# A change to a kernel

A Trainium2 kernel in raw Bass. Each change is traced through the code before it is run; then its result is given, and at the end why.

## The inputs

From the reference program:

~~~python
D_MODEL = 1024
BATCH = 1
SEQ = 1024
DEPTH = 1
PLE_DIM = 256
N_HEADS = 16
N_KV_HEADS = 2
HEAD_DIM = 64
GROUP = N_HEADS // N_KV_HEADS
ATTN_WIDTH = N_HEADS * HEAD_DIM
KV_WIDTH = N_KV_HEADS * HEAD_DIM
CONV_WIDTH = D_MODEL
CONV_KERNEL = 31
WINDOW = 128
BLOCK = 128
ROPE_DIM = HEAD_DIM // 4
ROPE_THETA = 500000.0
N_BRANCH = 2
EPS = 1e-6
MAX_POS_OFFSET = 1024
COL_SIZES = (CONV_WIDTH, CONV_WIDTH, CONV_WIDTH,
             ATTN_WIDTH, KV_WIDTH, KV_WIDTH, ATTN_WIDTH,
             D_MODEL, D_MODEL)
IN_WIDTH = sum(COL_SIZES)
kernel_name = "hybrid_conformer_conv_swa_sink_gated_merge"
_drawn_inputs = setup_inputs
def setup_inputs(seed: int = 0) -> dict:
    key = jax.random.key(seed)
    ks = jax.random.split(key, 20)
    f32 = jnp.float32
    x = jax.random.normal(ks[0], (BATCH, SEQ, D_MODEL), f32)
    p = jax.random.normal(ks[1], (DEPTH, BATCH, SEQ, PLE_DIM), f32)
    offsets = jax.random.randint(ks[2], (BATCH, 1), 0, MAX_POS_OFFSET, dtype=jnp.int32)
    positions = offsets + jnp.arange(SEQ, dtype=jnp.int32)[None, :]
    w_in = jax.random.normal(ks[3], (DEPTH, D_MODEL, IN_WIDTH), f32) * D_MODEL ** -0.5
    ln_pre = 1.0 + 0.05 * jax.random.normal(ks[4], (DEPTH, D_MODEL), f32)
    ln_post = 1.0 + 0.05 * jax.random.normal(ks[5], (DEPTH, D_MODEL), f32)
    w_dw = jax.random.normal(ks[6], (DEPTH, CONV_KERNEL, CONV_WIDTH), f32) * CONV_KERNEL ** -0.5
    b_dw = 0.02 * jax.random.normal(ks[7], (DEPTH, CONV_WIDTH), f32)
    conv_ln_g = 1.0 + 0.05 * jax.random.normal(ks[8], (DEPTH, CONV_WIDTH), f32)
    conv_ln_b = 0.02 * jax.random.normal(ks[9], (DEPTH, CONV_WIDTH), f32)
    w_pw = jax.random.normal(ks[10], (DEPTH, CONV_WIDTH, CONV_WIDTH), f32) * CONV_WIDTH ** -0.5
    sinks = 0.5 * jax.random.normal(ks[11], (DEPTH, N_HEADS), f32)
    w_br_conv = jax.random.normal(ks[12], (DEPTH, CONV_WIDTH, D_MODEL), f32) * CONV_WIDTH ** -0.5
    w_br_attn = jax.random.normal(ks[13], (DEPTH, ATTN_WIDTH, D_MODEL), f32) * ATTN_WIDTH ** -0.5
    w_out = jax.random.normal(ks[14], (DEPTH, D_MODEL, D_MODEL), f32) * D_MODEL ** -0.5
    w_ple_gate = jax.random.normal(ks[15], (DEPTH, D_MODEL, D_MODEL), f32) * D_MODEL ** -0.5
    w_ple_proj = jax.random.normal(ks[16], (DEPTH, PLE_DIM, D_MODEL), f32) * PLE_DIM ** -0.5
    return {"x": x, "p": p, "positions": positions, "w_in": w_in, "ln_pre": ln_pre,
            "ln_post": ln_post, "w_dw": w_dw, "b_dw": b_dw, "conv_ln_g": conv_ln_g,
            "conv_ln_b": conv_ln_b, "w_pw": w_pw, "sinks": sinks, "w_br_conv": w_br_conv,
            "w_br_attn": w_br_attn, "w_out": w_out, "w_ple_gate": w_ple_gate,
            "w_ple_proj": w_ple_proj}
def setup_inputs(seed=0):
    import zlib
    import numpy as np
    out = dict(_drawn_inputs(seed))
    spreads = {}
    factors = {'conv_ln_b': 4.323, 'sinks': 8.0}
    for name, (base, spread) in spreads.items():
        noise = np.random.default_rng([zlib.crc32(name.encode()), seed]).standard_normal(out[name].shape)
        drawn = base * np.exp(spread * noise) if base else spread * noise
        out[name] = __import__('jax').numpy.asarray(drawn.astype(out[name].dtype))
    for name, factor in factors.items():
        out[name] = (out[name] * factor).astype(out[name].dtype)
    return out
~~~

## The kernel

This version passes the check below. Parts that the changes do not touch are left out, as marked.

~~~python
from contextlib import ExitStack
import concourse.bass as bass
from concourse import mybir
F32 = mybir.dt.float32
F32R = mybir.dt.float32r
I32 = mybir.dt.int32
U32 = mybir.dt.uint32
ALU = mybir.AluOpType
ACT = mybir.ActivationFunctionType
AX_X = mybir.AxisListType.X
P = 128
D = 1024
S = 1024
KT = D // P
HALF = 512
PLE_KT = 2
TAPS = 31
PAD = TAPS - 1
HEADS = 16
NB = S // P
HD = 64
SUB = 32
EPS = 1e-6
SCALE = HD ** -0.5
ROT = 16
LAST_PARTS = (slice(0, 128), slice(128, 256), slice(256, 512), slice(512, 768), slice(768, 1024))
NEG = -3.0e38
MAGIC = 12582912.0
TWO_PI = (6.28125, 0.0019350051879882812, 3.0199159819567e-07)
A0 = 0
K_TILE, V_TILE = 32, 33
Q0 = 34
C0 = 42
D0 = 50
E0 = 58
F0 = 66
G0 = 74
H0 = 82
I0 = 98
TILES = 114
WTILES = 98
PLE_STEPS = 2
FIRST = 4 * P
WARM_UP = 12
PLE_FREES = (1, 1, 1, 3, 1, 1, 2, 1)
COL = {name: 8 * j for j, name in enumerate(("ln_pre", "ln_post", "ln_g", "ln_b", "b_dw"))}
COL_TAPS = 40
COL_INV = COL_TAPS + KT * TAPS
COL_SGN = COL_INV + 1
NCOL = COL_SGN + 1
def build(nc, dram):
    with ExitStack() as ctx:
        def sem(name):
            return ctx.enter_context(nc.semaphore(name))
        KB = 1024
        start = (nc.sbuf_base + 31) // 32 * 32
        RA, RB, RC, RD, RE = (start + 32 * KB * j for j in range(5))
        W = start + 160 * KB
        G = W + 24 * KB
        def at(name, shape, dt, offset):
            return nc.alloc_sbuf_tensor_at(name, [P] + shape, dt, offset=offset)
# ... lines 62 to 97 left out
        wout = at("wout", [KT, S], F32, RC)
        x1_hi = at("x1_hi", [KT, S], F32R, RE)
        x1_lo = at("x1_lo", [KT, S], F32R, RD)
        result = at("result", [KT, S], F32, RA)
        ple_all = at("ple_all", [KT, S], F32, RB)
        w_raw = at("w_raw", [2, KT * P], F32, W)
        w_hi = at("w_hi", [2, KT * P], F32R, W + 8 * KB)
        w_lo = at("w_lo", [2, KT * P], F32R, W + 16 * KB)
# ... lines 106 to 136 left out
        psg = ctx.enter_context(nc.psum_tensor("psg", [P, 2, S], F32))
        psb = ctx.enter_context(nc.psum_tensor("psb", [P, 4, HALF], F32))
# ... lines 139 to 152 left out
        w_lo_ready = sem("w_lo_ready")
        tile_done = sem("tile_done")
        ps_free = [sem("ps_free0"), sem("ps_free1")]
# ... lines 156 to 191 left out
        diag_lo_ready = sem("diag_lo_ready")
        centred = sem("centred")
        packed = [sem(f"packed{n}") for n in range(2)]
        unpacked = [sem(f"unpacked{n}") for n in range(2)]
        last_roped = sem("last_roped")
        rope_done = sem("rope_done")
        k_dup = sem("k_dup")
        v_turned = sem("v_turned")
        v_ready = sem("v_ready")
        scores_done = sem("scores_done")
        scores_read = sem("scores_read")
        prev_used = sem("prev_used")
        max_ready = sem("max_ready")
        exp_done = sem("exp_done")
        probs_ready = sem("probs_ready")
        turned = sem("turned")
        pt_masked = sem("pt_masked")
        pt_copied = sem("pt_copied")
        pv_done = sem("pv_done")
        o_ready = sem("o_ready")
        ln_scaled = sem("ln_scaled")
        ln_tanh = sem("ln_tanh")
        ln_full = sem("ln_full")
        out_ready = [sem("out_ready0"), sem("out_ready1")]
        stored = sem("stored")
        XT, XR, PT, WALL, COLS, CONST, POS, SINKS, OUT = (dram[n] for n in (
            "xT", "x_rows", "pT", "weights", "cols", "masks", "positions", "sinks_b", "outT"))
        GATES, PLE = dram["gates"], dram["ple"]
        banks01 = psb[:, 0:2, :].rearrange("p b s -> p (b s)")
        def score_banks(jp):
            return psb[:, 2 * jp:2 * jp + 2, :].rearrange("p b (h k) -> p (b h) k", h=2)
        psg_banks = psg[:].rearrange("p slot (b c) -> p (slot b) c", b=2)
        QUARTER = HALF // 2
        LAST_P = 2 * NB - 1
        def gate_bank(p):
            return psg_banks[:, 3 * (p % 2), :]
        def bank_pair(p):
            return slice(2, 4) if p % 2 or p > LAST_P else slice(0, 2)
        def whole_bank(p):
            return 2 if p % 2 == 0 else 1
        def turn_place(p, side, jp):
            if p == LAST_P:
                return 2 + side, jp * QUARTER
            if side == 0:
                return whole_bank(p), jp * QUARTER
            return bank_pair(p).start + jp, 0
        def four(g, jp):
            return slice(8 * g + 4 * jp, 8 * g + 4 * jp + 4)
        def col(name, k):
            return cols[:, k + COL[name]:k + COL[name] + 1]
        class Chain:
            def __init__(self, eng, s):
                self.eng, self.s, self.base, self.n = eng, s, 0, 0
            def step(self, ins):
                ins.then_inc(self.s, 1)
                self.n += 1
            def wait(self):
                self.eng.wait_ge(self.s, self.base + self.n)
            def enter(self, i, per, first=0):
                self.before, self.per = self.base + self.n, per
                self.base, self.n = (i - first) * per + self.before, 0
            def leave(self, times):
                assert self.n == self.per, (self.n, self.per)
                self.base, self.n = self.before + self.per * times, 0
        def pack_of(j):
            return (0, j + 1) if j < 3 else (1, j - 3)
        def ple_slot(t):
            return (0, 1, None, 0, 1, None, 1, None)[t]
        def ple_freed(t):
            slot = ple_slot(t)
            return ple_free if slot is None else ps_free[slot]
        P_PARTS = [(k, slice(h * HALF, (h + 1) * HALF)) for k in range(PLE_KT) for h in range(2)]
        def x1_beside(m):
            return ((), (0, 1), (2,), (3,), (4,), (5,), (6,), (7,))[m]
        def ple_beside(m):
            return ((), (0,), (1,), (2,), (3,), (4,), (5,), (6, 7))[m]
        def early_gates(m):
            return (2 * m, 2 * m + 1) if m < KT // 2 else ()
        def norm_beside(m):
            return ((0,), (1, 2), (3,), (4, 5), (6,), (7,), (), ())[m]
        block = ctx.enter_context(nc.Block())
        @block.sync
        def _(sp):
            def load_weights(step, slot, need=None):
                if need is not None:
                    sp.wait_ge(w_lo_ready, need)
                sp.dma_start(w_raw[:, slot, :], WALL[:, step, :]).then_inc(w_loaded[slot], 16)
            def spill_ple(t):
                sp.wait_ge(ple_freed(t), (1, 1, 1, 4, 2, 2, 4, 3)[t])
                sp.dma_start(PLE[:, t, :], ple_out[:, t, :]).then_inc(ple_spilled[t], 16)
# ... lines 282 to 307 left out
            def load_tile(t):
                load_weights(t + PLE_STEPS, t % 2, t + 1)
            def pack(j):
                n, c = pack_of(j)
                sp.wait_ge(ps_free[j % 2], (Q0 + j) // 2 + 5)
                for par in range(2):
                    sp.dma_start(packs[n][32 * c + 16 * par:32 * c + 16 * par + ROT, :],
                                 qo[par * HD:par * HD + ROT, j, :]).then_inc(packed[n], 16)
            def unpack(n):
                sp.wait_ge(rope_done, n + 1)
                for j in range(3 * n, 3 * n + 3):
                    c = pack_of(j)[1]
                    for par in range(2):
                        sp.dma_start(qo[par * HD:par * HD + ROT, j, :],
                                     packs[n][32 * c + 16 * par:32 * c + 16 * par + ROT, :]).then_inc(unpacked[n], 16)
# ... lines 323 to 335 left out
            unpack(0)
            for g in range(2):
                for half in range(2):
                    sp.dma_start(kdup[half * HD:half * HD + ROT, g, :], packs[0][ROT * g:ROT * g + ROT, :]).then_inc(k_dup, 16)
            sp.wait_ge(unpacked[0], 96)
            sp.wait_ge(k_dup, 128)
            for j in range(3, 6):
                pack(j)
                load_tile(Q0 + 4 + j)
            unpack(1)
            with sp.Fori(C0 // 2 + 1, H0 // 2) as i:
                for j in range(2):
                    load_weights(i * 2 + (PLE_STEPS + j), j, i * 2 + (j + 1))
            for first, tiles in ((H0, H0), (H0 + KT, H0), (I0, H0 + KT), (I0 + KT, H0 + KT)):
                with sp.Fori(0, KT // 2) as i:
                    for j in range(2):
                        load_weights(i * 2 + (tiles + PLE_STEPS + j), j, i * 2 + (first + j + 1))
            def store(h, m):
                sp.wait_ge(out_ready[h], m + 1)
                sp.dma_start(OUT[:, m, h * HALF:(h + 1) * HALF],
                             result[:, m, h * HALF:(h + 1) * HALF]).then_inc(stored, 16)
            for m in range(KT):
                for early in early_gates(m):
                    store(0, early)
                store(1, m)
            sp.wait_ge(stored, 16 * 2 * KT)
        @block.tensor
        def _(pe):
            def product(slot, rhs_hi, rhs_lo, ready=None, kts=KT, wslot=0, wk=0, halves=(0, 1), beside=None):
                for k in range(kts):
                    if beside is not None:
                        beside(k)
                    if ready is not None:
                        pe.wait_ge(lo_ready, ready + k + 1)
                    passes = ((w_hi, rhs_hi), (w_lo, rhs_hi), (w_hi, rhs_lo))
                    for n, (w, r) in enumerate(passes):
                        for h in halves:
                            mm = nc.tensor.matmul(psg[:, slot, h * HALF:(h + 1) * HALF],
                                                  w[:, wslot, (wk + k) * P:(wk + k + 1) * P],
                                                  r[:, k, h * HALF:(h + 1) * HALF],
                                                  start=(k == 0 and n == 0), stop=(k == kts - 1 and n == 2))
                mm.then_inc(tile_done, 1)
            def first_pair():
                order = [(slot, k) for k in range(KT - 3) for slot in range(2)]
                order += [(slot, k) for slot in range(2) for k in range(KT - 3, KT)]
                for slot, k in order:
                    passes = ((w_hi, h_hi), (w_lo, h_hi), (w_hi, h_lo))
                    if (slot, k) == (1, 0):
                        passes = ((w_hi, h_hi), (w_hi, h_lo), (w_lo, h_hi))
                    if k == 0:
                        pe.wait_ge(w_hi_ready, PLE_STEPS + 1 + slot)
                        pe.wait_ge(ps_free[slot], KT // 2)
                    if slot == 0:
                        pe.wait_ge(hi_ready, k + 1)
                    for n, (w, r) in enumerate(passes):
                        if k == 0 and w is w_lo:
                            pe.wait_ge(w_lo_ready, PLE_STEPS + 1 + slot)
                        if slot == 0 and r is h_lo:
                            pe.wait_ge(lo_ready, k + 1)
# ... lines 395 to 398 left out
                    if k == KT - 1:
                        mm.then_inc(tile_done, 1)
            def tile(a2, j, rhs_hi, rhs_lo, ready=None, halves=(0, 1), beside=None):
                pe.wait_ge(w_lo_ready, a2 * 2 + (j + PLE_STEPS + 1))
                pe.wait_ge(ps_free[j], a2 + 4)
                product(j, rhs_hi, rhs_lo, ready, wslot=j, halves=halves, beside=beside)
            def pairs(first, last, rhs_hi, rhs_lo, ready=None, halves=(0, 1)):
                with pe.Fori(first // 2, last // 2) as i:
                    tile(i, 0, rhs_hi, rhs_lo, ready, halves)
                    tile(i, 1, rhs_hi, rhs_lo, None, halves)
            def late_pair(first, rhs_hi, rhs_lo, ready, half):
# ... lines 410 to 412 left out
                for slot, k in order:
                    if k == 0:
                        pe.wait_ge(w_lo_ready, first + slot + PLE_STEPS + 1)
                        pe.wait_ge(ps_free[slot], first // 2 + 4)
                    if slot == 0:
# ... lines 418 to 421 left out
                    if k == KT - 1:
                        mm.then_inc(tile_done, 1)
            def norm_pair(first, rhs_hi, rhs_lo, ready, half, h):
                blocks = (range(NB // 2), range(NB // 2, NB))[h]
                def sum_squares(k):
                    if k == 6:
                        mean_square(sq_used, (h + 1) * KT, blocks)
                def roots(k):
                    if k == 3:
                        broadcast((h + 4,), (h,), diag_hi, diag_hi[:, NB // 2:])
                tile(first // 2, 0, rhs_hi, rhs_lo, ready, (half,), sum_squares)
                tile(first // 2, 1, rhs_hi, rhs_lo, None, (half,), roots)
            def mean_square(ready, count, blocks=range(NB), bank=2):
                pe.wait_ge(ready, count)
                for c in blocks:
                    mm = nc.tensor.matmul(psb[:, bank, c:c + 1], sums[:, c * P:(c + 1) * P], ones[:, 0:1].bitcast(F32),
                                          start=True, stop=True)
                mm.then_inc(msq_done, 1)
            def broadcast(counts, banks=(0, 1), hi=diag_hi, lo=diag_lo):
                for h, (n, bank) in enumerate(zip(counts, banks)):
                    for part, (source, ready) in enumerate(((hi, diag_ready), (lo, diag_lo_ready))):
                        pe.wait_ge(ready, n)
                        dg = source[:].rearrange("p c q -> p (c q)")
                        mm = nc.tensor.matmul(psb[:, bank, :], ones[:], dg[:, h * HALF:(h + 1) * HALF],
                                              start=(part == 0), stop=(part == 1))
                mm.then_inc(bcast_done, 1)
            def ple_pass(t, k, n, h):
                slot = ple_slot(t)
                cols_k = slice((k * 4 + t % 4) * P, (k * 4 + t % 4 + 1) * P)
                w, r = ((wp_hi, p_hi), (wp_lo, p_hi), (wp_hi, p_lo))[n]
                out = psb[:, 2 + h, :] if slot is None else psg[:, slot, h * HALF:(h + 1) * HALF]
                mm = nc.tensor.matmul(out, w[:, t // 4, cols_k], r[:, k, h * HALF:(h + 1) * HALF],
                                      start=(k == 0 and n == 0), stop=(k == PLE_KT - 1 and n == 2))
                if (k, n, h) == (PLE_KT - 1, 2, 1):
                    mm.then_inc(tile_done, 1)
            def ple_step(t, k):
                for n in range(3):
                    for h in range(2):
                        ple_pass(t, k, n, h)
            def ple_tile(t):
                for k in range(PLE_KT):
                    ple_step(t, k)
# ... lines 464 to 496 left out
            def turn_values(k):
                if k != 1:
                    return
                pe.wait_ge(ps_free[1], 4 + V_TILE // 2 + 1)
                for c in range(NB):
                    mm = nc.tensor.transpose(psb[:, 2 + c // 4, (c % 4) * P:(c % 4 + 1) * P], v_t[:, c * P:(c + 1) * P], ident[:])
                mm.then_inc(v_turned, 1)
# ... lines 504 to 556 left out
            def half_evicted(p):
                n, h = divmod(p, 2)
                if h == 0:
                    pe.wait_ge(half_free, n + 1)
                else:
                    pe.wait_ge(ps_free[n % 2], (C0 + n) // 2 + 5)
            def out_of(p, side, par):
                return psg_banks[par * HD:(par + 1) * HD, bank_pair(p + 1).start + side, QUARTER:HALF]
            def heads_of(turned_rows, par):
                return turned_rows.rearrange("p (jp par j) q -> p par jp (j q)", jp=2, par=2)[:, par]
            def outputs(p):
# ... lines 568 to 582 left out
                for side in range(2):
                    for par in range(2):
                        mm = nc.tensor.matmul(out_of(p, side, par), vmix[:, n, gs], heads_of(pt_all[:, side], par),
                                              start=(n == 0), stop=True)
                mm.then_inc(pv_done, 1)
            def attention(p):
                n, h = divmod(p, 2)
# ... lines 590 to 596 left out
                if h == 0:
                    pe.wait_ge(w_lo_ready, t + PLE_STEPS + 1)
                if n == 0:
                    pe.wait_ge(ps_free[h], C0 // 2 + 4)
# ... lines 601 to 604 left out
                for k in range(KT):
# ... lines 606 to 610 left out
                    for m, (w, r) in enumerate(((w_hi, h_hi), (w_lo, h_hi), (w_hi, h_lo))):
                        mm = nc.tensor.matmul(gate_bank(p), w[:, t % 2, k * P:(k + 1) * P], r[:, k, half],
                                              start=(k == 0 and m == 0), stop=(k == KT - 1 and m == 2))
                mm.then_inc((half_done, tile_done)[h], 1)
            for p in range(2 * NB):
                attention(p)
            def attention_end(k):
                if k == 1:
                    outputs(LAST_P - 1)
                elif k == 2:
                    turn(LAST_P)
                elif k == 5:
                    outputs(LAST_P)
            def conv_mean(k):
                if k != 1:
                    return
                pe.wait_ge(sums_hi_ready, 1)
                pe.wait_ge(sums_lo_ready, 1)
                for part, source in enumerate((sums_hi[:], sums_lo[:])):
                    for h in range(2):
                        mm = nc.tensor.matmul(psb[:, h, :], ones[:], source[:, h * HALF:(h + 1) * HALF],
                                              start=(part == 0), stop=(part == 1))
                mm.then_inc(mean_done, 1)
            pe.wait_ge(half_free, NB)
            pe.wait_ge(pt_copied, 2 * LAST_P)
            pe.wait_ge(o_ready, LAST_P - 1)
            tile(D0 // 2, 0, h_hi, h_lo, beside=attention_end)
            pe.wait_ge(o_ready, 2 * NB)
            tile(D0 // 2, 1, h_hi, h_lo, beside=conv_mean)
            pairs(D0 + 2, D0 + 6, h_hi, h_lo)
            tile(D0 // 2 + 3, 0, h_hi, h_lo, beside=lambda k: mean_square(var_summed, KT + 1) if k == 1 else None)
            tile(D0 // 2 + 3, 1, h_hi, h_lo, beside=lambda k: broadcast((3, 3), hi=diag_ln_hi, lo=diag_ln_lo) if k == 1 else None)
            pairs(E0, F0, o_hi, o_lo, KT)
            pairs(F0, G0, c_hi, c_lo, 2 * KT)
            pairs(G0, H0, y_hi, y_lo, 3 * KT)
            late_pair(H0, m_hi, m_lo, 4 * KT, 0)
            pairs(H0 + 2, H0 + KT, m_hi, m_lo, None, (0,))
            H1, I1 = H0 + KT, I0 + KT
            norm_pair(H1, m_hi, m_lo, None, 1, 0)
            pairs(H1 + 2, I0, m_hi, m_lo, None, (1,))
            norm_pair(I0, x1_hi, x1_lo, 5 * KT, 0, 1)
            pairs(I0 + 2, I1, x1_hi, x1_lo, None, (0,))
            pairs(I1, TILES, x1_hi, x1_lo, 6 * KT, (1,))
        @block.gpsimd
        def _(pool):
            own = Chain(pool, pool_own)
            nc.gpsimd.memset(ones[:].bitcast(F32), 1.0).then_inc(init_done, 1)
            own.step(nc.gpsimd.memset(expo[:], -0.5))
            pool.wait_ge(ones_rounded, 1)
            own.wait()
            own.step(nc.gpsimd.tensor_tensor(rstd[:], ones[:, 0:NB].bitcast(F32), expo[:], ALU.pow))
            nc.gpsimd.memset(sums[:], 0.0).then_inc(csum_done, 1)
            def rsqrt(n, c=slice(0, NB)):
                pool.wait_ge(msq_ready, n)
                own.wait()
                nc.gpsimd.tensor_tensor(rstd[:, c], mean_sq[:, c], expo[:, c], ALU.pow).then_inc(rstd_ready, 1)
            rsqrt(1, slice(0, NB // 2))
            rsqrt(2, slice(NB // 2, NB))
            pool.wait_ge(sin_ready, 1)
            own.step(nc.gpsimd.tensor_tensor(cos_t[:], v_t[:], v_t[:], ALU.mult))
            own.wait()
            nc.gpsimd.tensor_scalar(cos_t[:], cos_t[:], -2.0, 1.0, ALU.mult, ALU.add).then_inc(trig_ready, 1)
            nc.gpsimd.tensor_scalar(sin_t[:], sin_t[:], cols[:, COL_SGN:COL_SGN + 1], None, ALU.mult).then_inc(trig_ready, 1)
            pool.wait_ge(mean_done, 1)
            nc.gpsimd.memset(sums[:], 0.0).then_inc(var_summed, 1)
            rsqrt(3)
            rsqrt(4, slice(0, NB // 2))
            rsqrt(5, slice(NB // 2, NB))
        @block.scalar
        def _(act):
            def settled():
                act.nop(nofuse=True)
            def high(a2, j):
                act.wait_ge(w_loaded[j % 2], (a2 + j // 2) * 16 + 16)
                act.wait_ge(tile_done, a2 * 2 + (j + KT - 1))
                nc.scalar.activation(w_hi[:, j % 2, :], w_raw[:, j % 2, :], ACT.Copy).then_inc(w_hi_ready, 1)
            def product_done(a2, j):
                act.wait_ge(tile_done, a2 * 2 + (j + KT + 1))
            def read_out(a2, j):
                act.wait_ge(ps_free[j], a2 + 5)
            def split_high(dst, k, src, scale=1.0):
                settled()
                nc.scalar.activation(dst[:, k, :], src, ACT.Copy, scale=scale).then_inc(hi_ready, 1)
            def spill(dst, slot):
                act.dma_start(dst, ring[:, slot, :]).then_inc(spilled[slot], 16)
            act.wait_ge(w_first_loaded, 16)
            nc.scalar.activation(wp_hi[:, 0, 0:FIRST], wp_raw[:, 0, 0:FIRST], ACT.Copy).then_inc(w_first_hi, 1)
            for n, (k, part) in enumerate(P_PARTS):
# ... lines 699 to 701 left out
                act.wait_ge(p_loaded[min(n, 2)], 16)
                nc.scalar.activation(p_hi[:, k, part], p_raw[:, k, part], ACT.Copy).then_inc(p_hi_ready, 1)
            def read_ple(t):
                slot = ple_slot(t)
                src = psb[:, 2:4, :].rearrange("p b s -> p (b s)") if slot is None else psg[:, slot, :]
                act.wait_ge(tile_done, t + 1)
                nc.scalar.activation(ple_out[:, t, :], src, ACT.Copy).then_inc(ple_freed(t), PLE_FREES[t])
            def square_rows(c):
                act.wait_ge(row_loaded[c], 16)
                nc.scalar.activation(x_rows[:, c, :], x_rows[:, c, :], ACT.Square,
                                     accum_out=sq_sums[:, c:c + 1]).then_inc(rows_squared, 1)
            def first_high(j):
                act.wait_ge(w_loaded[j], 16)
                nc.scalar.activation(w_hi[:, j, :], w_raw[:, j, :], ACT.Copy).then_inc(w_hi_ready, 1)
            def h_high(k):
                act.wait_ge(full_ready, k + 1)
                split_high(h_hi, k, conv[:, k, :])
# ... lines 719 to 766 left out
            def query_pair(i, conv_over=False):
                for j in range(2):
                    high(i + Q0 // 2, j + 1)
                    product_done(i + Q0 // 2, j)
                    if conv_over:
                        act.wait_ge(conv_done, KT + 1)
                    settled()
                    nc.scalar.activation(qo[:, i * 2 + j, :], psg[:, j, :], ACT.Copy).then_inc(ps_free[j], 1)
# ... lines 775 to 785 left out
            def copy_turned(p):
                act.wait_ge(turned, p + 1)
                act.wait_ge(pv_done, p)
                if p == LAST_P:
                    for side in range(2):
                        nc.scalar.activation(pt_all[:, side].rearrange("p h q -> p (h q)"), psg_banks[:, 2 + side, :],
                                             ACT.Copy).then_inc(pt_copied, 1)
                    return
                nc.scalar.activation(pt_all[:, 0].rearrange("p h q -> p (h q)"), psg_banks[:, whole_bank(p), :],
                                     ACT.Copy).then_inc(pt_copied, 1)
                nc.scalar.activation(pt_all[:, 1].rearrange("p (jp h) q -> p jp (h q)", jp=2),
                                     psg_banks[:, bank_pair(p), 0:QUARTER], ACT.Copy).then_inc(pt_copied, 1)
# ... lines 798 to 811 left out
            def copy_outputs(p):
                n, g = divmod(p, 2)
                act.wait_ge(pv_done, p + 1)
                if p < LAST_P - 1:
                    act.wait_ge(turned, p + 2)
                nc.scalar.activation(qo[:, 4 * g:4 * g + 4, n * P:(n + 1) * P].rearrange("p m (b q) -> p b m q", b=2),
                                     psg_banks[:, bank_pair(p + 1), QUARTER:HALF].rearrange("p b (m q) -> p b m q", m=4), ACT.Copy).then_inc(o_ready, 1)
# ... lines 819 to 831 left out
            def spill_gate(n):
                act.wait_ge(gated, 2 * n + 2)
                spill(GATES[:, n + KT, :], n % 2)
            def next_high(p):
                n, h = divmod(p, 2)
                if h == 1:
                    high((C0 + n) // 2, n % 2 + 2)
# ... lines 839 to 863 left out
            def square_conv(c):
                act.wait_ge(centred, c + 1)
                if c >= 2:
                    act.wait_ge(var_summed, c)
                nc.scalar.activation(ring[:, c % 2, :], conv[:, c, :], ACT.Square).then_inc(sq_made, 1)
# ... lines 869 to 879 left out
            def load_gate(r, slot, a2):
                act.wait_ge(ps_free[slot], a2 + 4)
                act.dma_start(ring[:, slot, :], GATES[:, r, :]).then_inc(gate_loaded[slot], 16)
            def norm_tanh(k):
                act.wait_ge(ln_scaled, k + 1)
                if k >= 2:
                    act.wait_ge(ln_full, k - 1)
                nc.scalar.activation((tanh_t, work)[k % 2][:], conv[:, k, :], ACT.Tanh, bias=half_b[:, k:k + 1],
                                     scale=half_g[:, k:k + 1]).then_inc(ln_tanh, 1)
            def c_high(k):
                act.wait_ge(ln_full, k + 1)
                split_high(c_hi, k, conv[:, k, :], 0.5)
            act.wait_ge(bcast_done, 2)
            for m in range(KT):
                a2, j = (E0 + m) // 2, m % 2
                load_gate(m, j, a2)
                if m == 0:
                    act.wait_ge(tile_done, E0 + KT)
                for k in norm_beside(m):
                    norm_tanh(k)
# ... lines 900 to 920 left out
            def x_back(h, k):
                act.dma_start(x_ring[:, k % 4, :], XT[:, k, h * HALF:(h + 1) * HALF]).then_inc(x_again[k % 4], 16)
            for k in range(4):
                x_back(0, k)
            def w_out_rows(a2, j, m, h):
                half = slice(h * HALF, (h + 1) * HALF)
                settled()
                nc.scalar.activation(wout[:, m, half], psg[:, j, half], ACT.Copy)
                act.wait_ge(sq_used, m + h * KT)
                nc.scalar.activation(square[:], psg[:, j, half], ACT.Square).then_inc(ps_free[j], 1)
            def w_out_tile(a2, j, m, h):
                product_done(a2, j)
                w_out_rows(a2, j, m, h)
                high(a2, j + 2)
            def x1_high(h, k):
                half = slice(h * HALF, (h + 1) * HALF)
                act.wait_ge(full_ready, (3 + h) * KT + k + 1)
                nc.scalar.activation(x1_hi[:, k, half], wout[:, k, half], ACT.Copy).then_inc(hi_ready, 1)
                if (h, k) < (1, KT - 4):
                    x_back(h + (k + 4) // KT, (k + 4) % KT)
            def gate_tile(a2, j, m, h, more=True):
                half = slice(h * HALF, (h + 1) * HALF)
                product_done(a2, j)
                nc.scalar.activation(result[:, m, half], psg[:, j, half], ACT.Tanh, scale=0.5).then_inc(ps_free[j], 1)
                if more:
                    high(a2, j + 2)
            with act.Fori(0, KT // 2) as i:
                for j in range(2):
                    product_done(i + H0 // 2, j)
                    high(i + H0 // 2, j + 2)
                    w_out_rows(i + H0 // 2, j, i * 2 + j, 0)
            for m in range(KT):
                for k in x1_beside(m):
                    x1_high(0, k)
                w_out_tile((H0 + KT + m) // 2, m % 2, m, 1)
            for m in range(KT):
                for k in x1_beside(m):
                    x1_high(1, k)
                gate_tile((I0 + m) // 2, m % 2, m, 0)
                for k in ple_beside(m):
                    act.dma_start(ple_all[:, k, :], PLE[:, k, :]).then_inc(ple_loaded, 16)
            with act.Fori(0, KT // 2 - 1) as i:
                for j in range(2):
                    gate_tile(i + (I0 + KT) // 2, j, i * 2 + j, 1)
            gate_tile(TILES // 2 - 1, 0, KT - 2, 1, more=False)
            gate_tile(TILES // 2 - 1, 1, KT - 1, 1, more=False)
        @block.vector
        def _(dve):
            own = Chain(dve, vec)
            stt = nc.vector.scalar_tensor_tensor
            def product_done(a2, j):
                dve.wait_ge(tile_done, a2 * 2 + (j + KT + 1))
            def low(step, slot):
                dve.wait_ge(w_hi_ready, step + 1)
                nc.vector.tensor_tensor(w_lo[:, slot, :], w_raw[:, slot, :], w_hi[:, slot, :].bitcast(F32),
                                        ALU.subtract).then_inc(w_lo_ready, 1)
            def tile_low(t):
                low(t + PLE_STEPS, t % 2)
            def split_low(dst, hi, k, src, count, scale=1.0):
                dve.wait_ge(hi_ready, count)
                stt(dst[:, k, :], src, scale, hi[:, k, :].bitcast(F32), ALU.mult, ALU.subtract).then_inc(lo_ready, 1)
            def variance(n, c=slice(0, NB)):
                dve.wait_ge(msq_done, n - 2)
                nc.vector.tensor_scalar(mean_sq[:, c], psb[:, 2, c], 1.0 / D, EPS, ALU.mult, ALU.add).then_inc(msq_ready, 1)
            def variance_of_rows(c):
                dve.wait_ge(rows_squared, c.stop)
                nc.vector.tensor_scalar(mean_sq[:, c], sq_sums[:, c], 1.0 / D, EPS, ALU.mult, ALU.add).then_inc(msq_ready, 1)
            def diagonal(n, c=slice(0, NB), hi=diag_hi, lo=diag_lo, at=0):
                k = c.stop - c.start
                dve.wait_ge(rstd_ready, n)
                def scaled(into, factors, ready):
                    nc.vector.tensor_tensor(into[:, at:at + k, :], ident[:].rearrange("p (a q) -> p a q", a=1).to_broadcast([P, k, P]),
                                            factors[:, c].rearrange("p (c a) -> p c a", a=1).to_broadcast([P, k, P]),
                                            ALU.mult).then_inc(ready, 1)
                own.step(nc.vector.tensor_copy(rstd_hi[:, c], rstd[:, c]))
                scaled(hi, rstd, diag_ready)
                own.wait()
                own.step(nc.vector.tensor_tensor(rstd_lo[:, c], rstd[:, c], rstd_hi[:, c].bitcast(F32), ALU.subtract))
                own.wait()
                scaled(lo, rstd_lo, diag_lo_ready)
            dve.wait_ge(init_done, 1)
# ... lines 1002 to 1005 left out
            for n, (k, part) in enumerate(P_PARTS):
                if n == 2:
                    dve.wait_ge(w_hi_ready, 1)
                    nc.vector.tensor_tensor(wp_lo[:, 0, FIRST:], wp_raw[:, 0, FIRST:], wp_hi[:, 0, FIRST:].bitcast(F32),
                                            ALU.subtract).then_inc(w_lo_ready, 1)
                dve.wait_ge(p_hi_ready, n + 1)
                nc.vector.tensor_tensor(p_lo[:, k, part], p_raw[:, k, part], p_hi[:, k, part].bitcast(F32),
                                        ALU.subtract).then_inc(p_lo_ready, 1)
            def read_ple(t):
                slot = ple_slot(t)
                src = psb[:, 2:4, :].rearrange("p b s -> p (b s)") if slot is None else psg[:, slot, :]
                dve.wait_ge(tile_done, t + 1)
                nc.vector.tensor_copy(ple_out[:, t, :], src).then_inc(ple_freed(t), PLE_FREES[t])
            read_ple(0)
            read_ple(1)
            dve.wait_ge(w_hi_ready, 2)
            nc.vector.tensor_tensor(wp_lo[:, 1, :], wp_raw[:, 1, :], wp_hi[:, 1, :].bitcast(F32),
                                    ALU.subtract).then_inc(w_lo_ready, 1)
            read_ple(2)
            first, second = slice(0, NB // 2), slice(NB // 2, NB)
# ... lines 1026 to 1035 left out
            def norm_column(k):
                dve.wait_ge(x_loaded[k], 16)
                stt(conv[:, k, :], conv[:, k, :], col("ln_pre", k), banks01, ALU.mult, ALU.mult).then_inc(full_ready, 1)
            def low_column(k):
                dve.wait_ge(ple_spilled[k], 16)
                split_low(h_lo, h_hi, k, conv[:, k, :], k + 1)
# ... lines 1042 to 1073 left out
            def conv_input(i):
                product_done(i * 2, 1)
                dve.wait_ge(ps_free[0], i * 2 + 5)
                if i >= 2:
                    dve.wait_ge(conv_done, i)
                stt(u[i % 2][:, PAD:], tanh_t[:], 1.0, psg[:, 1, :], ALU.add, ALU.mult).then_inc(ps_free[1], 1)
            def add_to_mean(i):
                dve.wait_ge(conv_done, i + 2)
                dve.wait_ge(csum_done, i + 1)
                nc.vector.tensor_tensor(sums[:], sums[:], conv[:, i, :], ALU.add).then_inc(csum_done, 1)
            def conv_steps():
                for i in range(KT):
                    def tap(j):
                        return cols[:, COL_TAPS + i * TAPS + j:COL_TAPS + i * TAPS + j + 1]
# ... lines 1088 to 1107 left out
            def taps(n):
                for _ in range(n):
                    next(steps, None)
# ... lines 1111 to 1116 left out
            def rope(n, rows, columns, loaded):
                t, rotated = packs[n][0:rows, columns], rtmp[0:rows, columns]
                dve.wait_ge(packed[n], loaded)
                dve.wait_ge(trig_ready, 2)
                dve.nop(nofuse=True)
                own.step(nc.vector.stream_shuffle(rotated, t, swap))
                own.wait()
                own.step(nc.vector.tensor_tensor(rotated, rotated, sin_t[0:rows, columns], ALU.mult))
                own.step(nc.vector.tensor_tensor(t, t, cos_t[0:rows, columns], ALU.mult))
                own.wait()
                nc.vector.tensor_tensor(t, t, rotated, ALU.add).then_inc(rope_done, 1)
# ... lines 1128 to 1153 left out
            def heads(ap, n):
                return ap.rearrange("p (a q) -> p a q", a=1).to_broadcast([P, n, P])
# ... lines 1156 to 1169 left out
            def with_sinks(p):
                g8 = slice(8 * (p % 2), 8 * (p % 2) + 8)
                own.wait()
                own.step(stt(smax[:, g8], smax[:, g8], SCALE, sinks[:, g8], ALU.mult, ALU.max))
                own.wait()
                own.step(nc.vector.tensor_scalar(nmax[:, g8], smax[:, g8], -1.0, None, ALU.mult))
                own.wait()
                nc.vector.tensor_tensor(esink[:, g8], sinks[:, g8], smax[:, g8], ALU.subtract).then_inc(max_ready, 1)
# ... lines 1178 to 1191 left out
            def mask_turned(p, side):
                if p < 2:
                    return
                rows = slice(side * HD, side * HD + HD)
                dve.wait_ge(pt_copied, 2 * p + 1 + side)
                dve.wait_ge(pv_done, p)
                nc.vector.tensor_tensor(pt_prev[rows], pt_all[rows, side],
                                        mixed[rows, rows].rearrange("p (a q) -> p a q", a=1).to_broadcast([HD, HEADS // 2, HD]),
                                        ALU.mult).then_inc(pt_masked, 1)
            def gate_half(p):
                n, h = divmod(p, 2)
                half = slice(h * HALF, (h + 1) * HALF)
                dve.wait_ge(tanh_ready, p + 1)
                dve.wait_ge(spilled[n % 2], (n // 2) * 16 + 16 * 8)
                if h == 0:
                    dve.wait_ge(half_free, n + 1)
                else:
                    dve.wait_ge(ps_free[n % 2], (C0 + n) // 2 + 5)
                stt(ring[:, n % 2, half], tanh_t[:, half], 1.0, gate_val[:], ALU.add, ALU.mult).then_inc(gated, 1)
            def value_steps(first, last):
                dve.wait_ge(v_ready, 4)
                upper_half, lower_half = slice(0, HD), slice(HD, P)
                mid = min(last, NB - 2)
                nc.vector.tensor_tensor(vstep[upper_half, first:last, :], vmix[upper_half, first:last, :],
                                        vmix[upper_half, first + 1:last + 1, :], ALU.subtract).then_inc(vstep_ready, 1)
                nc.vector.tensor_tensor(vstep[lower_half, first:mid, :], vmix[lower_half, first + 2:mid + 2, :],
                                        vmix[lower_half, first + 1:mid + 1, :], ALU.subtract).then_inc(vstep_ready, 1)
                if last == NB - 1:
                    nc.vector.tensor_tensor(vstep[lower_half, NB - 2, :], v_last[lower_half], vmix[lower_half, NB - 1, :],
                                            ALU.subtract).then_inc(vstep_ready, 1)
# ... lines 1222 to 1256 left out
            def centre(c):
                dve.wait_ge(mean_done, 1)
                stt(conv[:, c, :], banks01, -1.0 / D, conv[:, c, :], ALU.mult, ALU.add).then_inc(centred, 1)
            def add_to_variance(c):
                dve.wait_ge(sq_made, c + 1)
                dve.wait_ge(var_summed, c + 1)
                nc.vector.tensor_tensor(sums[:], sums[:], ring[:, c % 2, :], ALU.add).then_inc(var_summed, 1)
# ... lines 1264 to 1281 left out
            def norm_scale(k):
                dve.wait_ge(bcast_done, 2)
                nc.vector.tensor_tensor(conv[:, k, :], conv[:, k, :], banks01, ALU.mult).then_inc(ln_scaled, 1)
            def norm_finish(k):
                dve.wait_ge(ln_tanh, k + 1)
                own.step(nc.vector.tensor_scalar(conv[:, k, :], conv[:, k, :], col("ln_g", k), col("ln_b", k), ALU.mult, ALU.add))
                own.wait()
                stt(conv[:, k, :], (tanh_t, work)[k % 2][:], 1.0, conv[:, k, :], ALU.add, ALU.mult).then_inc(ln_full, 1)
            def c_low(k):
                split_low(c_lo, c_hi, k, conv[:, k, :], k + (2 * KT + 1), 0.5)
            def gate(a2, j, r):
                product_done(a2, j)
                dve.wait_ge(gate_loaded[j], r * 16)
# ... lines 1295 to 1309 left out
            with dve.Fori(0, KT // 2) as i:
                for j in range(2):
                    m = i * 2 + j
                    gate(i + F0 // 2, j, i + 5)
                    dve.wait_ge(lo_ready, m + 3 * KT)
                    nc.vector.tensor_tensor(work[:], psg[:, j, :], ring[:, j, :], ALU.mult).then_inc(ps_free[j], 1)
                    low(i * 2 + (j + F0 + 2 + PLE_STEPS), j)
                    split_low(y_lo, y_hi, m, work[:], m + (3 * KT + 1), 0.5)
            with dve.Fori(0, KT // 2) as i:
                for j in range(2):
                    m = i * 2 + j
                    gate(i + G0 // 2, j, i + 9)
                    dve.wait_ge(full_ready, m + 2 * KT)
                    stt(work[:], ring[:, j, :], 1.0, psg[:, j, :], ALU.add, ALU.mult).then_inc(ps_free[j], 1)
                    dve.wait_ge(ps_free[j], i + (G0 // 2 + 5))
                    nc.vector.tensor_tensor(merged[:, m, :], merged[:, m, :], work[:], ALU.add).then_inc(full_ready, 1)
                    low(i * 2 + (j + G0 + 2 + PLE_STEPS), j)
                    split_low(m_lo, m_hi, m, merged[:, m, :], m + (4 * KT + 1), 0.5)
            own.step(nc.vector.memset(sums[:], 0.0))
            own.wait()
            def add_square(a2, j, m, h):
                half = slice(h * HALF, (h + 1) * HALF)
                dve.wait_ge(ps_free[j], a2 + 5)
                dve.wait_ge(sq_used, m + h * KT)
                nc.vector.tensor_tensor(sums[:, half], sums[:, half], square[:], ALU.add).then_inc(sq_used, 1)
            def x1_full(h, k):
                half = slice(h * HALF, (h + 1) * HALF)
                dve.wait_ge(bcast_done, 3 + h)
                own.step(stt(wout[:, k, half], wout[:, k, half], col("ln_post", k), psb[:, h, :], ALU.mult, ALU.mult))
                own.wait()
                dve.wait_ge(x_again[k % 4], 16 * (2 * h + k // 4 + 1))
                nc.vector.tensor_tensor(wout[:, k, half], wout[:, k, half], x_ring[:, k % 4, :], ALU.add).then_inc(full_ready, 1)
            def x1_low(h, k):
                half = slice(h * HALF, (h + 1) * HALF)
                dve.wait_ge(hi_ready, (5 + h) * KT + k + 1)
                nc.vector.tensor_tensor(x1_lo[:, k, half], wout[:, k, half], x1_hi[:, k, half].bitcast(F32),
                                        ALU.subtract).then_inc(lo_ready, 1)
            def some_x1(h, m):
                for k in x1_beside(m):
                    x1_full(h, k)
                for k in x1_beside(m):
                    x1_low(h, k)
            def gate_tiles(h, ms):
                half = slice(h * HALF, (h + 1) * HALF)
                for m in ms:
                    dve.wait_ge(ps_free[m % 2], (I0 + h * KT + m) // 2 + 5)
                    own.step(stt(result[:, m, half], result[:, m, half], 1.0, ple_all[:, m, half], ALU.add, ALU.mult))
                own.wait()
                for m in ms:
                    stt(result[:, m, half], result[:, m, half], 0.5, wout[:, m, half], ALU.mult, ALU.add).then_inc(out_ready[h], 1)
            with dve.Fori(0, KT // 2) as i:
                for j in range(2):
                    low(i * 2 + (j + H0 + 2 + PLE_STEPS), j)
                    add_square(i + H0 // 2, j, i * 2 + j, 0)
            for m in range(KT):
                if m == 0:
                    variance(4, slice(0, NB // 2))
                    diagonal(4, slice(0, NB // 2), lo=diag_hi[:, NB // 2:])
                some_x1(0, m)
                add_square((H0 + KT + m) // 2, m % 2, m, 1)
                tile_low(H0 + KT + m + 2)
            for m in range(KT):
                if m == 0:
                    variance(5, slice(NB // 2, NB))
                    diagonal(5, slice(NB // 2, NB), lo=diag_hi[:, NB // 2:])
                some_x1(1, m)
                tile_low(I0 + m + 2)
            dve.wait_ge(ple_loaded, 16 * KT)
            for m in range(KT):
                if m < KT - 2:
                    tile_low(I0 + KT + m + 2)
                if early_gates(m):
                    gate_tiles(0, early_gates(m))
                gate_tiles(1, (m,))
SHAPES = {"xT": [P, KT, S], "x_rows": [P, NB, D], "pT": [P, PLE_KT, S], "weights": [P, PLE_STEPS + WTILES, KT * P], "cols": [P, NCOL],
          "masks": [P, 3, P], "positions": [P, S], "sinks_b": [P, HEADS]}
def kernel(x, p, positions, w_in, ln_pre, ln_post, w_dw, b_dw, conv_ln_g, conv_ln_b,
           w_pw, sinks, w_br_conv, w_br_attn, w_out, w_ple_gate, w_ple_proj):
    import numpy as np
    import concourse.bacc as bacc
    from concourse.bass_utils import run_bass_kernel_spmd
    def k_major(w):
        k, n = w.shape
        return w.reshape(k // P, P, n // P, P).transpose(1, 2, 0, 3).reshape(P, n // P, (k // P) * P)
    w_in = k_major(np.asarray(w_in)[0])
    val, glu, cgate, q, k, v, agate, gconv, gattn = np.split(w_in, np.cumsum([8, 8, 8, 8, 1, 1, 8, 8]), axis=1)
    first = np.stack([glu, val, gconv, gattn], axis=2).reshape(P, 4 * KT, KT * P)
    ple = k_major(np.asarray(w_ple_proj)[0]).reshape(P, PLE_STEPS, 4, PLE_KT, P).transpose(0, 1, 3, 2, 4).reshape(P, PLE_STEPS, KT * P)
    weights = np.concatenate([ple, first, k, v, q, cgate, agate] +
                             [k_major(np.asarray(w)[0]) for w in (w_br_attn, w_pw, w_br_conv, w_out, w_ple_gate)], axis=1)
    per_tile = lambda a: np.asarray(a)[0].reshape(KT, P).T
    taps = np.asarray(w_dw)[0].reshape(TAPS, KT, P).transpose(2, 1, 0).reshape(P, KT * TAPS)
    dim = np.arange(P) % ROT
    inv = (500000.0 ** (-(dim % 8) / 8.0)).astype(np.float32)
    sgn = np.where(dim < 8, -1.0, 1.0).astype(np.float32)
    cols = np.concatenate([per_tile(a) for a in (ln_pre, ln_post, conv_ln_g, conv_ln_b, b_dw)] +
                          [taps, inv[:, None], sgn[:, None]], axis=1)
    part, free = np.arange(P)[:, None], np.arange(P)[None, :]
    masks = np.stack([part == free, np.where(part < HD, part > free, part <= free), free > part], axis=1).astype(np.float32)
    order = [2 * (4 * g + 2 * jp + j2) + par for g in range(2) for jp in range(2) for par in range(2) for j2 in range(2)]
    arrays = {
        "xT": np.asarray(x)[0].T.reshape(KT, P, S).transpose(1, 0, 2),
        "x_rows": np.asarray(x)[0].reshape(NB, P, D).transpose(1, 0, 2),
        "pT": np.asarray(p)[0, 0].T.reshape(PLE_KT, P, S).transpose(1, 0, 2),
        "weights": weights, "cols": cols, "masks": masks,
        "positions": np.broadcast_to(np.asarray(positions), (P, S)),
        "sinks_b": np.broadcast_to(np.asarray(sinks)[0][order], (P, HEADS)),
    }
    arrays = {n: np.ascontiguousarray(a) for n, a in arrays.items()}
    nc = bacc.Bacc("TRN2", target_bir_lowering=False, num_devices=1)
    dram = {n: nc.dram_tensor(n, SHAPES[n], mybir.dt.from_np(a.dtype), kind="ExternalInput").ap() for n, a in arrays.items()}
    dram["gates"] = nc.dram_tensor("gates", [P, 3 * KT, S], F32, kind="Internal").ap()
    dram["ple"] = nc.dram_tensor("ple", [P, KT, S], F32, kind="Internal").ap()
    dram["outT"] = nc.dram_tensor("outT", [P, KT, S], F32, kind="ExternalOutput").ap()
    build(nc, dram)
    r = run_bass_kernel_spmd(nc, [arrays], core_ids=[0])
    out = r.results[0]["outT"]
    return out.transpose(1, 0, 2).reshape(D, S).T[None]
~~~

## The check

Each version is built for the chip and then run in the instruction-level simulator with its race detector on. The run must end, and the outputs must be finite and agree with the reference within bounds. A version can fail by a data race, a semaphore race, a deadlock, NaN or inf, wrong values, a read of memory that it has not written, or a refusal by the build. The simulator fills memory that was never written with NaN and refuses most reads of bytes that still belong to an earlier tile. The race detector takes semaphore waits and drains, with what follows from them, as order. Queue order serves between TensorE's matmuls and transposes, except in the row-tile case below; on another engine it does not order a compute instruction's write after an earlier compute instruction's read, whatever the distance. It also counts as data races, when nothing orders them, two engines on one PSUM bank and 32-partition quadrant, reads included; two matmuls from different row tiles of one tiling mode into one bank and quadrant; and two Pool instructions in which different Q7 cores both read or both write the same 16 partitions, the cores being counted from each operand's start partition. A wait on an engine's compute instruction covers its earlier compute instructions. Most reads of SBUF or PSUM bytes last written under another tensor's name are refused, padding included.

## Change 1, to the kernel above

~~~diff
--- before.py
+++ after.py
@@ -23,6 +23,8 @@
 EPS = 1e-6
 SCALE = HD ** -0.5
 ROT = 16
+END_PARTS = (slice(512, 768), slice(768, 1024))
+END_BANKS = (slice(0, 256), slice(768, 1024))
 LAST_PARTS = (slice(0, 128), slice(128, 256), slice(256, 512), slice(512, 768), slice(768, 1024))
 NEG = -3.0e38
 MAGIC = 12582912.0
@@ -213,6 +215,8 @@
         ln_tanh = sem("ln_tanh")
         ln_full = sem("ln_full")
         out_ready = [sem("out_ready0"), sem("out_ready1")]
+        end_done = sem("end_done")
+        end_tanh = sem("end_tanh")
         stored = sem("stored")
         XT, XR, PT, WALL, COLS, CONST, POS, SINKS, OUT = (dram[n] for n in (
             "xT", "x_rows", "pT", "weights", "cols", "masks", "positions", "sinks_b", "outT"))
@@ -357,8 +361,12 @@
             for m in range(KT):
                 for early in early_gates(m):
                     store(0, early)
-                store(1, m)
-            sp.wait_ge(stored, 16 * 2 * KT)
+                if m < KT - 1:
+                    store(1, m)
+            for n, part in enumerate(END_PARTS):
+                sp.wait_ge(out_ready[1], KT + n)
+                sp.dma_start(OUT[:, KT - 1, part], result[:, KT - 1, part]).then_inc(stored, 16)
+            sp.wait_ge(stored, 16 * (2 * KT + 1))
         @block.tensor
         def _(pe):
             def product(slot, rhs_hi, rhs_lo, ready=None, kts=KT, wslot=0, wk=0, halves=(0, 1), beside=None):
@@ -650,7 +658,16 @@
             pairs(H1 + 2, I0, m_hi, m_lo, None, (1,))
             norm_pair(I0, x1_hi, x1_lo, 5 * KT, 0, 1)
             pairs(I0 + 2, I1, x1_hi, x1_lo, None, (0,))
-            pairs(I1, TILES, x1_hi, x1_lo, 6 * KT, (1,))
+            pairs(I1, TILES - 2, x1_hi, x1_lo, 6 * KT, (1,))
+            tile(TILES // 2 - 1, 0, x1_hi, x1_lo, None, (1,))
+            pe.wait_ge(w_lo_ready, TILES + PLE_STEPS)
+            pe.wait_ge(ps_free[1], TILES // 2 + 3)
+            for part, bank, done in zip(END_PARTS, END_BANKS, (end_done, tile_done)):
+                for k in range(KT):
+                    for n, (w, r) in enumerate(((w_hi, x1_hi), (w_lo, x1_hi), (w_hi, x1_lo))):
+                        mm = nc.tensor.matmul(psg[:, 1, bank], w[:, 1, k * P:(k + 1) * P], r[:, k, part],
+                                              start=(k == 0 and n == 0), stop=(k == KT - 1 and n == 2))
+                mm.then_inc(done, 1)
         @block.gpsimd
         def _(pool):
             own = Chain(pool, pool_own)
@@ -963,7 +980,10 @@
                 for j in range(2):
                     gate_tile(i + (I0 + KT) // 2, j, i * 2 + j, 1)
             gate_tile(TILES // 2 - 1, 0, KT - 2, 1, more=False)
-            gate_tile(TILES // 2 - 1, 1, KT - 1, 1, more=False)
+            act.wait_ge(end_done, 1)
+            nc.scalar.activation(result[:, KT - 1, END_PARTS[0]], psg[:, 1, END_BANKS[0]], ACT.Tanh, scale=0.5).then_inc(end_tanh, 1)
+            product_done(TILES // 2 - 1, 1)
+            nc.scalar.activation(result[:, KT - 1, END_PARTS[1]], psg[:, 1, END_BANKS[1]], ACT.Tanh, scale=0.5).then_inc(end_tanh, 1)
         @block.vector
         def _(dve):
             own = Chain(dve, vec)
@@ -1380,7 +1400,14 @@
                     tile_low(I0 + KT + m + 2)
                 if early_gates(m):
                     gate_tiles(0, early_gates(m))
-                gate_tiles(1, (m,))
+                if m < KT - 1:
+                    gate_tiles(1, (m,))
+            for n, part in enumerate(END_PARTS):
+                dve.wait_ge(end_tanh, n + 1)
+                own.step(stt(result[:, KT - 1, part], result[:, KT - 1, part], 1.0, ple_all[:, KT - 1, part], ALU.add, ALU.mult))
+                own.wait()
+                stt(result[:, KT - 1, part], result[:, KT - 1, part], 0.5, wout[:, KT - 1, part],
+                    ALU.mult, ALU.add).then_inc(out_ready[1], 1)
 SHAPES = {"xT": [P, KT, S], "x_rows": [P, NB, D], "pT": [P, PLE_KT, S], "weights": [P, PLE_STEPS + WTILES, KT * P], "cols": [P, NCOL],
           "masks": [P, 3, P], "positions": [P, S], "sinks_b": [P, HEADS]}
 def kernel(x, p, positions, w_in, ln_pre, ln_post, w_dw, b_dw, conv_ln_g, conv_ln_b,
~~~

### Trace

1. The hunks, in the diff's order.
   - Constants: `END_PARTS` = columns 512:768 and 768:1024 of a row. `END_BANKS` = columns 0:256 and 768:1024 of a `psg` slot.
   - Two new semaphores, `end_done` and `end_tanh`.
   - SP: `store(1, 7)` becomes two stores of 256 columns, on `out_ready[1]` at 8 and 9. The final `stored` wait goes from 16·16 to 16·17.
   - PE: `pairs(I1, TILES, ...)` ends two tiles earlier. Tile 112 is called alone. Tile 113 is written out as two column groups, one increment each on `end_done` and `tile_done`.
   - ACT: the last `gate_tile` becomes two Tanh reads of 256 columns, each incrementing `end_tanh`, with no `ps_free[1]` increment.
   - DVE: `gate_tiles(1, (7,))` becomes two part loops, each ending in an `out_ready[1]` increment.

2. PE loop bounds. `I1 = 106`, so `pairs(I1, TILES - 2, ...)` runs `Fori(53, 56)`: i = 53, 54, 55, tiles 106 to 111. `tile(TILES // 2 - 1, 0, ...)` is `tile(56, 0)`, tile 112. The hand-written group is tile 113. None is skipped or repeated.
   `ready=None` for tile 112 drops the `lo_ready` waits. Could `x1_lo` half 1 be unwritten then? Tile 106 waited `lo_ready` up to 6·8 + 8 = 56 on this same engine, which covers all eight k of half 1. Closed.

3. Waits of tile 113. The old `tile(56, 1)` waited `w_lo_ready` ≥ 56·2 + (1 + 2 + 1) = 116, and the new line waits `TILES + PLE_STEPS` = 116. The old `ps_free[1]` wait was 56 + 4 = 60; the new one is 57 + 3 = 60. Are the weights of tile 113 in `w_hi[:, 1]` and `w_lo[:, 1]`? ACT's `gate_tile` for tile 111 still runs `high(55, 3)`, and DVE's `tile_low` at m = 5 is `tile_low(98 + 8 + 7)`, tile 113. Both are unchanged and neither needs anything from the new lines. Closed.

4. Operands and PSUM banks. `psg` is [P, 2, 1024] fp32, so slot 1 is two 2 KiB banks: columns 0:512 and 512:1024. `END_BANKS[0]` lies wholly in the first, `END_BANKS[1]` wholly in the second. Each output is 256 fp32 = 1 KiB within one bank, and `r[:, k, part]` is 256 columns to match.
   Does the second group's `start=True` damage the first group's result? The Trainium skill's PSUM page says such a matmul clears bits only in the bank it writes, over the quadrants written, and no data. The first group is in another bank, and already complete. Each group starts on (k, n) = (0, 0) and runs 24 matmuls. Closed.

5. Bank conflict between PE and ACT. ACT reads `psg[:, 1, 0:256]` after `end_done` ≥ 1 while PE may be writing `psg[:, 1, 768:1024]`. The banks differ, so no bank and quadrant is shared. The second read waits `product_done(56, 1)`: `tile_done` ≥ 112 + 1 + 8 + 1 = 122 = TILES + KT, whose last increment is now the second group's last matmul.
   Who last touched the first bank? The half-0 tiles used it, tile 105 last, evicted by `gate_tile` with m = 7, h = 0, whose `ps_free[1]` increment is older than the 60 waited on. The other bank was last read by the Tanh of tile 111, which makes exactly 60 (55 + 5). While PE begins tile 113, ACT may still read tile 112 from slot 0, which is another pair of banks. Closed.

6. The lost `ps_free[1]` increment. Does anything still wait for 61? The only such wait was `gate_tiles(1, (7,))`: (98 + 8 + 7) // 2 + 5 = 61, and that call is now guarded by `if m < KT - 1`. At m = 6 the wait is on `ps_free[0]`, (112) // 2 + 5 = 61, which the retained `gate_tile(56, 0, 6, 1, more=False)` supplies. No PE wait beyond 60 on `ps_free[1]` is left. No deadlock arises here.

7. ACT's writes to `result`. `result[:, 7, 512:768]` is now written somewhat earlier, after the first group of tile 113 instead of its end. `result` lies in RA, whose earlier tenants are partly in left-out lines. Could an old reader remain? ACT's position already follows the completed tile 112, and row 7's half 0 was overwritten as far back as tile 105. PE's only operands in tile 113 are `w_hi`, `w_lo` (W region), `x1_hi` (RE) and `x1_lo` (RD), so the earlier write meets no read of RA by the second group. Each Tanh writes the 256 columns whose products it reads: bank 0:256 holds output columns 512:768, and 768:1024 holds 768:1024.

8. DVE tail. For n = 0: `end_tanh` ≥ 1, then the in-place `stt` with `ple_all[:, 7, 512:768]`, `own.wait()`, and the 0.5 multiply with the `wout` add. For n = 1 it waits for 2. One engine makes both increments in its queue, and the Trainium skill's PSUM page calls that queue strict FIFO, so 1 can only mean the first Tanh.
   Is `ple_all` ready? `dve.wait_ge(ple_loaded, 16 * KT)` stands before the loop. Is `wout` row 7 half 1 settled? `x1_low(1, 7)` waited on `hi_ready`, and ACT's increment followed `full_ready` for that row. DVE's second stt reads the first's output only after `own.wait()`, and the chain is used outside any `Fori`. ACT may be writing 768:1024 while DVE works on 512:768, and these bytes are disjoint. All operands are SBUF fp32 on all partitions.

9. Stores. `out_ready[1]` is incremented for m = 0 to 6 (7), then twice, giving 9. SP waits 1 to 7 in `store(1, m)`, then 8 and 9. One producer engine makes all of them, in order. The first end store reads only 512:768 while DVE writes 768:1024, so it overlaps no pending write. Output DMAs: 8 for half 0, 7 for half 1, 2 for the end = 17, and the final wait is 16·17 = 272. The output is fully covered: 512:768 and 768:1024 complete row 7. Closed exactly.

10. Left-out parts. `late_pair` is only partly printed, but it works on tiles 82 and 83 and is not reached by the change. Some semaphore declarations are also left out, so the total cannot be formed; two names is a small growth.

11. Weighing. No fault was found. The riskiest new access is ACT reading slot 1 while PE still writes slot 1; it is closed by `END_BANKS = (slice(0, 256), slice(768, 1024))`, which puts the two groups in different banks. The removed `ps_free[1]` increment loses its only waiter along with it. The forecast is that the run ends and the values agree.

Verdict before the run: it passes the check (chance of passing: 95 in 100).

### Result

The version passed the check. It also gave the right result on a Trainium2 chip.

## Why change 1 passed

A near version failed with a data race:

~~~text
PsumBankConflict: PSUM bank conflict (core 0): Activation READ(psg) and the earlier PE WRITE(psg) both use PSUM bank 3, partitions 0-31, and nothing orders them: the earlier instruction is PE instruction #5711 and engine Activation is only synchronized with PE instructions through #5692.
Prior Instruction I-3680 :  PE Matmult out=[dt.float32@psg_set+1792:[[2048, 128], [1, 256]]] in=[dt.float32r@x1_hi_88_set+6912:[[8192, 128], [1, 256]], dt.float32r@w_hi_93_set+1792:[[2048, 128], [1, 128]]] start_tensor_calc=False stop_tensor_calc=False tile_size=(128, 128) tile_position=(0, 0) 
[cut]
~~~

From that version to this one:

~~~diff
--- before.py
+++ after.py
@@ -25,4 +25,5 @@
 ROT = 16
 END_PARTS = (slice(512, 768), slice(768, 1024))
+END_BANKS = (slice(0, 256), slice(768, 1024))
 LAST_PARTS = (slice(0, 128), slice(128, 256), slice(256, 512), slice(512, 768), slice(768, 1024))
 NEG = -3.0e38
@@ -662,8 +663,8 @@
             pe.wait_ge(w_lo_ready, TILES + PLE_STEPS)
             pe.wait_ge(ps_free[1], TILES // 2 + 3)
-            for part, done in zip(END_PARTS, (end_done, tile_done)):
+            for part, bank, done in zip(END_PARTS, END_BANKS, (end_done, tile_done)):
                 for k in range(KT):
                     for n, (w, r) in enumerate(((w_hi, x1_hi), (w_lo, x1_hi), (w_hi, x1_lo))):
-                        mm = nc.tensor.matmul(psg[:, 1, part], w[:, 1, k * P:(k + 1) * P], r[:, k, part],
+                        mm = nc.tensor.matmul(psg[:, 1, bank], w[:, 1, k * P:(k + 1) * P], r[:, k, part],
                                               start=(k == 0 and n == 0), stop=(k == KT - 1 and n == 2))
                 mm.then_inc(done, 1)
@@ -981,7 +982,7 @@
             gate_tile(TILES // 2 - 1, 0, KT - 2, 1, more=False)
             act.wait_ge(end_done, 1)
-            nc.scalar.activation(result[:, KT - 1, END_PARTS[0]], psg[:, 1, END_PARTS[0]], ACT.Tanh, scale=0.5).then_inc(end_tanh, 1)
+            nc.scalar.activation(result[:, KT - 1, END_PARTS[0]], psg[:, 1, END_BANKS[0]], ACT.Tanh, scale=0.5).then_inc(end_tanh, 1)
             product_done(TILES // 2 - 1, 1)
-            nc.scalar.activation(result[:, KT - 1, END_PARTS[1]], psg[:, 1, END_PARTS[1]], ACT.Tanh, scale=0.5).then_inc(end_tanh, 1)
+            nc.scalar.activation(result[:, KT - 1, END_PARTS[1]], psg[:, 1, END_BANKS[1]], ACT.Tanh, scale=0.5).then_inc(end_tanh, 1)
         @block.vector
         def _(dve):
~~~

The place most easily broken is the last tile, where ACT reads the first column group of `psg` slot 1 while PE still multiplies the second. `act.wait_ge(end_done, 1)` orders ACT only after the first group's last matmul; nothing orders the second group's matmuls with that Tanh.

`END_BANKS = (slice(0, 256), slice(768, 1024))` keeps this right. A slot is 1024 fp32, two 2 KiB banks, so slot 1 is banks 2 and 3; the first group sits in bank 2 and the second in bank 3. The operand columns `r[:, k, part]` and the `result` columns still use `END_PARTS`.

The near version put both groups at `END_PARTS`, columns 512:768 and 768:1024, both in bank 3. Its message names an ACT read and an earlier PE write in "PSUM bank 3", the write at `psg_set+1792`: 1024 + 768, the second group's start. ACT was synchronized only through #5692, and the write is #5711. Different columns did not help. The rule is in the message, in the check's text and on the Trainium skill's PSUM page: a bank and quadrant, not an address, must be guarded.

The trace in hindsight. The forecast was right. Step 5 decided it, with step 4's split of slot 1 into two banks: PE writes 768:1024 while ACT reads 0:256. The recounts hold: 116 for `w_lo_ready`, 60 for `ps_free[1]`, 122 for `tile_done`, 9 for `out_ready[1]`, 272 for `stored`, 24 matmuls a group. Step 7 met RA tenants in left-out lines and rested on the printed operands of tile 113; step 10 could not total the semaphores. The pass settles both for the simulator, and the right result on the chip is reported for this version. The near version on a chip: not run.

To carry over. When a tile's product is split by columns so that another engine reads one part while PE still writes the next, check that the parts lie in different PSUM banks; disjoint columns of one bank still conflict.
